# Off-diagonal SSD product in the mixers: 64-row matmuls on C and state halves, two-bank PSUM layout, moved evacuation and diagonal step

A Trainium2 kernel in raw Bass, reviewed for correctness before it was run.

## The reference

~~~python
import math
import jax, jax.numpy as jnp
from jax import lax
import numpy as np
D_MODEL = 1024
BATCH = 1
SEQ = 512
DEPTH = 1
DEC_BATCH = 1
DEC_SEQ = 1024
PAST_LEN = 128
N_HEADS_ATTN = 8
QK_NOPE_DIM = 64
QK_ROPE_DIM = 32
V_HEAD_DIM = 64
Q_LORA_RANK = 256
KV_LORA_RANK = 128
ROPE_THETA = 10000.0
Q_BLOCK = 128
D_ATTN = N_HEADS_ATTN * V_HEAD_DIM
N_HEADS_SSD = 8
SSD_HEAD_DIM = 64
D_SSD = N_HEADS_SSD * SSD_HEAD_DIM
SSD_GROUPS = 2
D_STATE = 64
D_CONV = 5
CHUNK = 128
CONV_DIM = D_SSD + 2 * SSD_GROUPS * D_STATE
D_MIX = D_ATTN + D_SSD
D_IN_PROJ = Q_LORA_RANK + KV_LORA_RANK + QK_ROPE_DIM + D_SSD + CONV_DIM + 2 * N_HEADS_SSD
N_EXPERTS = 16
CAPACITY_FACTOR = 2
D_EXPERT = 2048
N_MOD = 6
EPS = 1e-6
kernel_name = 'hymba_mla_ssd_ec_moe_encoder'
def _rms(x):
    xf = x.astype(jnp.float32)
    return xf * lax.rsqrt(jnp.mean(xf * xf, axis=-1, keepdims=True) + EPS)
def _rmsnorm(x, w):
    return (_rms(x) * w.astype(jnp.float32)).astype(x.dtype)
def _rope_tables(seq, dtype):
    pos = jnp.arange(seq, dtype=jnp.float32)
    inv = 1.0 / (ROPE_THETA ** (jnp.arange(0, QK_ROPE_DIM, 2, dtype=jnp.float32) / QK_ROPE_DIM))
    ang = pos[:, None] * inv[None, :]
    return jnp.cos(ang).astype(dtype), jnp.sin(ang).astype(dtype)
def _rope(x, cos, sin):
    x1, x2 = jnp.split(x, 2, axis=-1)
    return jnp.concatenate([x1 * cos - x2 * sin, x2 * cos + x1 * sin], axis=-1)
def _mla(cq, ckv, kr, q_norm_w, w_uq, kv_norm_w, w_ukv, attn_norm_w):
    b, s, _ = cq.shape
    cos, sin = _rope_tables(s, cq.dtype)
    q = (_rmsnorm(cq, q_norm_w) @ w_uq).reshape(b, s, N_HEADS_ATTN, QK_NOPE_DIM + QK_ROPE_DIM)
    q_nope, q_rope = jnp.split(q, [QK_NOPE_DIM], axis=-1)
    q_rope = _rope(q_rope, cos[:, None, :], sin[:, None, :])
    kv = (_rmsnorm(ckv, kv_norm_w) @ w_ukv).reshape(b, s, N_HEADS_ATTN, QK_NOPE_DIM + V_HEAD_DIM)
    k_nope, v = jnp.split(kv, [QK_NOPE_DIM], axis=-1)
    k_rope = _rope(kr, cos, sin)
    scale = (QK_NOPE_DIM + QK_ROPE_DIM) ** -0.5
    nb = s // Q_BLOCK
    def to_blocks(t):
        return jnp.moveaxis(t.reshape(b, nb, Q_BLOCK, N_HEADS_ATTN, t.shape[-1]), 1, 0)
    def attend(blk):
        qn, qr = blk
        sc = jnp.einsum('bqhd,bkhd->bhqk', qn, k_nope) + jnp.einsum('bqhr,bkr->bhqk', qr, k_rope)
        p = jax.nn.softmax(sc.astype(jnp.float32) * scale, axis=-1).astype(v.dtype)
        return jnp.einsum('bhqk,bkhd->bqhd', p, v)
    o = lax.map(attend, (to_blocks(q_nope), to_blocks(q_rope)))
    o = jnp.moveaxis(o, 0, 1).reshape(b, s, D_ATTN)
    return _rmsnorm(o, attn_norm_w)
def _dwconv(u, w, bias):
    out = lax.conv_general_dilated(u, w[:, None, :], window_strides=(1,),
                                   padding=[(D_CONV // 2, D_CONV // 2)],
                                   dimension_numbers=('NWC', 'WIO', 'NWC'),
                                   feature_group_count=u.shape[-1])
    return out + bias
def _ssd_scan(x, dt, a, bm, cm):
    b, l, nh, p = x.shape
    g, n = bm.shape[2], bm.shape[3]
    r = nh // g
    nc = l // CHUNK
    x = x.astype(jnp.float32).reshape(b, nc, CHUNK, g, r, p)
    dt = dt.reshape(b, nc, CHUNK, g, r)
    bm = bm.astype(jnp.float32).reshape(b, nc, CHUNK, g, n)
    cm = cm.astype(jnp.float32).reshape(b, nc, CHUNK, g, n)
    cs = jnp.cumsum(dt * a.reshape(g, r), axis=2)
    lower = jnp.tril(jnp.ones((CHUNK, CHUNK), bool))[None, None, :, :, None, None]
    seg = cs[:, :, :, None] - cs[:, :, None, :]
    decay_in = jnp.exp(jnp.where(lower, seg, -jnp.inf))
    cb = jnp.einsum('bcqgn,bcsgn->bcqsg', cm, bm)
    m = cb[..., None] * decay_in * dt[:, :, None]
    y_diag = jnp.einsum('bcqsgr,bcsgrp->bcqgrp', m, x)
    decay_out = jnp.exp(cs[:, :, -1:] - cs)
    states = jnp.einsum('bcsgn,bcsgr,bcsgrp->bcgrpn', bm, decay_out * dt, x)
    chunk_decay = jnp.exp(cs[:, :, -1])
    def step(carry, inp):
        st, dec = inp
        return carry * dec[..., None, None] + st, carry
    init = jnp.zeros((b, g, r, p, n), jnp.float32)
    _, s_in = lax.scan(step, init, (jnp.moveaxis(states, 1, 0), jnp.moveaxis(chunk_decay, 1, 0)))
    s_in = jnp.moveaxis(s_in, 0, 1)
    y_off = jnp.einsum('bcqgn,bcgrpn->bcqgrp', cm, s_in) * jnp.exp(cs)[..., None]
    return (y_diag + y_off).reshape(b, l, nh, p)
def _ssd_mixer(z, xbc, dt_raw, conv_w, conv_b, a_log, dt_bias, d_skip, ssd_norm_w):
    b, s, _ = z.shape
    f32 = jnp.float32
    xbc = jax.nn.silu(_dwconv(xbc, conv_w, conv_b))
    xs, bm, cm = jnp.split(xbc, [D_SSD, D_SSD + SSD_GROUPS * D_STATE], axis=-1)
    xh = xs.reshape(b, s, N_HEADS_SSD, SSD_HEAD_DIM)
    bm = bm.reshape(b, s, SSD_GROUPS, D_STATE)
    cm = cm.reshape(b, s, SSD_GROUPS, D_STATE)
    dt = jax.nn.softplus(dt_raw.astype(f32).reshape(b, s, 2, N_HEADS_SSD) + dt_bias.astype(f32))
    a = -jnp.exp(a_log.astype(f32))
    flip = lambda t: jnp.flip(t, axis=1)
    y_fwd = _ssd_scan(xh, dt[:, :, 0], a[0], bm, cm)
    y_bwd = flip(_ssd_scan(flip(xh), flip(dt[:, :, 1]), a[1], flip(bm), flip(cm)))
    y = y_fwd + y_bwd + d_skip.astype(f32)[:, None] * xh.astype(f32)
    y = y.reshape(b, s, D_SSD) * jax.nn.silu(z.astype(f32))
    y = _rms(y.reshape(b, s, SSD_GROUPS, D_SSD // SSD_GROUPS)).reshape(b, s, D_SSD)
    return (y * ssd_norm_w.astype(f32)).astype(z.dtype)
def _ec_moe(h, w_router, w_gate, w_up, w_down):
    b, s, d = h.shape
    t = b * s
    tok = h.reshape(t, d)
    aff = jax.nn.softmax((tok @ w_router).astype(jnp.float32), axis=-1)
    cap = max(1, CAPACITY_FACTOR * t // N_EXPERTS)
    gate, idx = lax.top_k(aff.T, cap)
    xe = tok[idx]
    hid = jax.nn.silu(jnp.einsum('ecd,edf->ecf', xe, w_gate)) * jnp.einsum('ecd,edf->ecf', xe, w_up)
    ye = jnp.einsum('ecf,efd->ecd', hid, w_down) * gate[..., None].astype(h.dtype)
    out = jnp.zeros_like(tok).at[idx.reshape(-1)].add(ye.reshape(-1, d))
    return out.reshape(b, s, d)
def _layer(x, c, w_ada, b_ada, norm1_w, w_in, q_norm_w, w_uq, kv_norm_w, w_ukv, attn_norm_w,
           conv_w, conv_b, a_log, dt_bias, d_skip, ssd_norm_w, w_out, norm2_w,
           w_router, w_gate, w_up, w_down):
    mod = jax.nn.silu(c) @ w_ada + b_ada
    sh1, sc1, g1, sh2, sc2, g2 = jnp.split(mod[:, None, :], N_MOD, axis=-1)
    h = _rmsnorm(x, norm1_w) * (1.0 + sc1) + sh1
    proj = h @ w_in
    offs = np.cumsum([Q_LORA_RANK, KV_LORA_RANK, QK_ROPE_DIM, D_SSD, CONV_DIM]).tolist()
    cq, ckv, kr, z, xbc, dt_raw = jnp.split(proj, offs, axis=-1)
    y_attn = _mla(cq, ckv, kr, q_norm_w, w_uq, kv_norm_w, w_ukv, attn_norm_w)
    y_ssd = _ssd_mixer(z, xbc, dt_raw, conv_w, conv_b, a_log, dt_bias, d_skip, ssd_norm_w)
    x = x + g1 * (jnp.concatenate([y_attn, y_ssd], axis=-1) @ w_out)
    h = _rmsnorm(x, norm2_w) * (1.0 + sc2) + sh2
    return x + g2 * _ec_moe(h, w_router, w_gate, w_up, w_down)
def setup_inputs(seed: int = 0) -> dict:
    key = jax.random.key(seed)
    ks = jax.random.split(key, 32)
    f32 = jnp.float32
    nrm = lambda k, shape, sc: jax.random.normal(k, shape, f32) * sc
    gain = lambda k, shape: 1.0 + 0.05 * jax.random.normal(k, shape, f32)
    L = DEPTH
    dt0 = jnp.exp(jax.random.uniform(ks[14], (L, 2, N_HEADS_SSD), f32, math.log(1e-3), math.log(1e-1)))
    return {
        'x_prompt': nrm(ks[0], (BATCH, SEQ, D_MODEL), 1.0),
        'x_sample': nrm(ks[1], (DEC_BATCH, DEC_SEQ, D_MODEL), 1.0),
        'c_prompt': nrm(ks[2], (BATCH, D_MODEL), 1.0),
        'c_sample': nrm(ks[3], (DEC_BATCH, D_MODEL), 1.0),
        'w_ada': nrm(ks[4], (L, D_MODEL, N_MOD * D_MODEL), 0.5 * D_MODEL ** -0.5),
        'b_ada': nrm(ks[5], (L, N_MOD * D_MODEL), 0.01),
        'norm1_w': gain(ks[6], (L, D_MODEL)),
        'w_in': nrm(ks[7], (L, D_MODEL, D_IN_PROJ), D_MODEL ** -0.5),
        'q_norm_w': gain(ks[8], (L, Q_LORA_RANK)),
        'w_uq': nrm(ks[9], (L, Q_LORA_RANK, N_HEADS_ATTN * (QK_NOPE_DIM + QK_ROPE_DIM)), Q_LORA_RANK ** -0.5),
        'kv_norm_w': gain(ks[10], (L, KV_LORA_RANK)),
        'w_ukv': nrm(ks[11], (L, KV_LORA_RANK, N_HEADS_ATTN * (QK_NOPE_DIM + V_HEAD_DIM)), KV_LORA_RANK ** -0.5),
        'attn_norm_w': gain(ks[12], (L, D_ATTN)),
        'conv_w': nrm(ks[13], (L, D_CONV, CONV_DIM), D_CONV ** -0.5),
        'conv_b': nrm(ks[15], (L, CONV_DIM), 0.01),
        'a_log': jnp.log(jax.random.uniform(ks[16], (L, 2, N_HEADS_SSD), f32, 1.0, 16.0)),
        'dt_bias': dt0 + jnp.log(-jnp.expm1(-dt0)),
        'd_skip': gain(ks[17], (L, N_HEADS_SSD)),
        'ssd_norm_w': gain(ks[18], (L, D_SSD)),
        'w_out': nrm(ks[19], (L, D_MIX, D_MODEL), D_MIX ** -0.5),
        'norm2_w': gain(ks[20], (L, D_MODEL)),
        'w_router': nrm(ks[21], (L, D_MODEL, N_EXPERTS), D_MODEL ** -0.5),
        'w_gate': nrm(ks[22], (L, N_EXPERTS, D_MODEL, D_EXPERT), D_MODEL ** -0.5),
        'w_up': nrm(ks[23], (L, N_EXPERTS, D_MODEL, D_EXPERT), D_MODEL ** -0.5),
        'w_down': nrm(ks[24], (L, N_EXPERTS, D_EXPERT, D_MODEL), D_EXPERT ** -0.5),
        'final_norm_w': gain(ks[25], (D_MODEL,)),
    }
def reference(x_prompt, x_sample, c_prompt, c_sample, w_ada, b_ada, norm1_w, w_in,
              q_norm_w, w_uq, kv_norm_w, w_ukv, attn_norm_w, conv_w, conv_b, a_log,
              dt_bias, d_skip, ssd_norm_w, w_out, norm2_w, w_router, w_gate, w_up,
              w_down, final_norm_w):
    layer_params = (w_ada, b_ada, norm1_w, w_in, q_norm_w, w_uq, kv_norm_w, w_ukv, attn_norm_w,
                    conv_w, conv_b, a_log, dt_bias, d_skip, ssd_norm_w, w_out, norm2_w,
                    w_router, w_gate, w_up, w_down)
    def trunk(x, c):
        for i in range(DEPTH):
            x = _layer(x, c, *[prm[i] for prm in layer_params])
        return _rmsnorm(x, final_norm_w)
    y_prompt = trunk(x_prompt, c_prompt)
    y_sample = trunk(x_sample, c_sample)
    return (y_prompt, y_sample)
_drawn_inputs = setup_inputs
def setup_inputs(seed=0):
    import zlib
    import numpy as np
    out = dict(_drawn_inputs(seed))
    spreads = {}
    factors = {'b_ada': 3.719,
     'norm1_w': 3.203,
     'q_norm_w': 8.0,
     'kv_norm_w': 4.241,
     'attn_norm_w': 5.35,
     'conv_b': 8.0,
     'd_skip': 148.817,
     'ssd_norm_w': 4.385,
     'norm2_w': 5.853}
    for name, (base, spread) in spreads.items():
        noise = np.random.default_rng([zlib.crc32(name.encode()), seed]).standard_normal(out[name].shape)
        drawn = base * np.exp(spread * noise) if base else spread * noise
        out[name] = __import__('jax').numpy.asarray(drawn.astype(out[name].dtype))
    for name, factor in factors.items():
        out[name] = (out[name] * factor).astype(out[name].dtype)
    return out
~~~

## The kernel before

This version passed the check below.

Parts that the change does not touch are left out, as marked.

~~~python
from contextlib import ExitStack
import concourse.bass as bass
from concourse import mybir
ALU = mybir.AluOpType
ACT = mybir.ActivationFunctionType
AX_X = mybir.AxisListType.X
F32 = mybir.dt.float32
U32 = mybir.dt.uint32
F32R = mybir.dt.float32r
P = 128
D = 1024
KD = D // P
T_OF = (512, 1024)
NT = sum(T_OF) // P
TILES = ((0, 4), (4, 12))
NH, DN, DR, DV = 8, 64, 32, 64
DQK = DN + DR
QL, KVL = 256, 128
NS, HP, DS = 8, 64, 64
DSSD = NS * HP
CONV = DSSD + 2 * 2 * DS
KC = CONV // P
TAPS = 5
NAT = QL + KVL + DR
Z0, X0, DT0 = NAT, NAT + DSSD, NAT + DSSD + CONV
DIN = DT0 + 2 * NS
NE, FE = 16, 2048
CAP = (64, 128)
EPS = 1e-6
SCALE = float(DQK) ** -0.5
SPANS = ((0, 2, 0), (2, 4, 0), (4, 10, 1), (10, 12, 1))
COLS = {}
# ... lines 33 to 37 left out
NCOL = _at
ROW_DTB, ROW_ALOG, ROW_D, NROW = 0, 16, 32, 40
M_ID, M_LE, M_GT, M_GE, M_LT, M_ONE = range(6)
D_CSF, D_CSB, D_OUTF, D_OUTB, D_TOT = range(5)
R_Z, R_XN, R_CB, R_CT, R_SF, R_SB = 0, 512, 1024, 1280, 1408, 1664
R_DT = 1920
RW = 1984
N_LATER = TILES[1][1] - TILES[1][0]
# ... lines 46 to 83 left out
class Core:
    def __init__(self, nc, ctx, io):
        self.nc, self.ctx, self.io = nc, ctx, io
        self.banks = ctx.enter_context(nc.psum_tensor("banks", [P, 8 * 512], F32))
# ... lines 88 to 106 left out
    def sbuf(self, name, shape, dtype=F32):
        return self.ctx.enter_context(self.nc.sbuf_tensor(name, shape, dtype))
    def small(self, name, shape, dtype=F32):
        return self.stage.enter_context(self.nc.sbuf_tensor(name, shape, dtype))
    def once(self, name, shape, dtype=F32):
        if name not in self.kept:
            self.kept[name] = self.small(name, shape, dtype)
        return self.kept[name]
    def sem(self, name):
        if name not in self.sems:
            self.sems[name] = self.nc.alloc_semaphore(name)
# ... lines 118 to 132 left out
    def dram(self, name, shape):
        return self.nc.dram_tensor(name, shape, F32, kind="Internal").ap()
# ... lines 135 to 151 left out
ARENA = 44032
A_KT, A_WUQ, A_V = 0, 8192, 9728
A_KN, A_JUNKM, A_MIXT = 13824, 15360, 15872
A_QN, A_CN, A_CT2, A_ROT = 17920, 19456, 20224, 20992
A_REC, A_CBDT, A_QT = 21504, 25472, 27520
A_KROT, A_MODT, A_E = 29568, 29824, 29952
A_LATER = 31168
A_SLAB = A_NAT = A_LATER
A_P, A_PT, A_O, A_Y, A_OT = 35264, 37312, 39360, 41408, 43456
SLABS = 4
# ... lines 162 to 182 left out
NPAIR = NT // 2
LATE_ODD = (NT - 3, NT - 1)
L_DT, L_Z, L_X = NAT, NAT + 16, NAT + 16 + DSSD
F_X, F_XB1, F_XC, F_XCT, F_XNAT, F_CB, F_XW, F_BN = 0, 2048, 3608, 5144, 6680, 7192, 7704, 8728
F_SOFT, F_W, F_NAT, F_Z, F_DOUT = 8984, 9176, 9216, 9632, 10144
F_SB, F_BTZ, F_CARRY, F_STEPS, F_DTR, F_APOS = 10240, 12032, 12544, 13056, 13312, 13376
F_KJUNK, F_KT4, F_KSS = F_XC, F_XC + 1024, F_XC + 768
F_FULL = 12096
F_SLAB, F_RAW_NZ, F_RAW_X = 2048, (10240, 2048, 3904), (6144, 10240)
FRONT = 13392
E_FULL, E_XB0 = 0, 1024
E_RAW_NZ, E_RAW_DT, E_MODT = 0, 1856, 1984
E_NAT, E_WUKV, E_CQ = 0, 640, 1664
E_SUMS, E_XT = 0, 768
EARLY = 2584
# ... lines 198 to 208 left out
class EarlyKeys:
# ... lines 210 to 260 left out
    def terms(self, pool, turns, d):
# ... lines 262 to 264 left out
        for part, steps in enumerate((kept["steps_high"][:].bitcast(F32), kept["steps_low"][:])):
            ins = self.nc.gpsimd.tensor_tensor(
                kept["decay_steps"][:, part, d], core.masks[:, (M_LE, M_GE)[d], :].unsqueeze(1).broadcast_to([P, NS, P]),
                steps[:, 0, 8 * d:8 * d + 8].unsqueeze(2).broadcast_to([P, NS, P]), ALU.mult)
        ins.then_inc((self.terms_f, self.terms_b)[d], 2 - d)
    def spread_dt(self, pool, d):
        ins = self.nc.gpsimd.tensor_tensor(
            self.cbdt[d], self.core.masks[:, (M_LE, M_GE)[d], :].unsqueeze(1).broadcast_to([P, NS, P]),
            self.dt[:, 8 * d:8 * d + 8].unsqueeze(2).broadcast_to([P, NS, P]), ALU.mult)
        if d:
            ins.then_inc(self.dt_spread, 1)
    def squares(self, act):
        act.wait_ge(self.sem("kv_in0"), 16)
# ... lines 278 to 403 left out
def inputs(core, A):
# ... lines 405 to 407 left out
    E = core.early
# ... lines 409 to 477 left out
    with nc.Block() as block:
# ... lines 479 to 1037 left out
        def _(pe):
# ... lines 1039 to 1092 left out
            def nat(t):
# ... lines 1094 to 1096 left out
                pe.wait_ge(nat_free, t)
                by_token(t, b_N[:, 0:L_Z], slice(0, L_Z)).then_inc(nat_mm, 1)
            def zed(t):
                pe.wait_ge(z_free, t)
                by_token(t, b_Z, slice(L_Z, L_X)).then_inc(z_mm, 1)
            def decays(q):
                if 0 <= q < NPAIR:
# ... lines 1104 to 1128 left out
            def chunk_state(t):
                if has(t):
# ... lines 1131 to 1134 left out
                    for d in range(2):
                        for grp in range(2):
                            mm = nc.tensor.matmul(b_S3[64 * grp:64 * grp + 64, 256 * d:256 * d + 256],
                                                  bn[t % 2][:, 64 * grp:64 * grp + 64], xw[:, d, 256 * grp:256 * grp + 256],
                                                  start=True, stop=True)
                    mm.then_inc(st_mm, 1)
# ... lines 1141 to 1216 left out
def keys(core, A):
# ... lines 1218 to 1269 left out
    def on_dve(dve):
        norm = dve_steps(dve)
        def take_kv(g, i, j):
# ... lines 1273 to 1275 left out
            ropes = core.rope[:, bass.ds(i, 1)].rearrange("p o s f -> p (o s f)")
            spread = [t.unsqueeze(1).broadcast_to([P, NH, 16]) for t in rot]
            nc.vector.tensor_tensor(rot[0], kr[:, 0:16], ropes[:, 0:16], ALU.mult)
            nc.vector.tensor_tensor(rot[1], kr[:, 16:32], ropes[:, 16:32], ALU.mult)
# ... lines 1280 to 1331 left out
def mixers(core, A, r, own_keys, ahead):
# ... lines 1333 to 1352 left out
    mix = [A.at(A_MIXT + 1024 * j, 8, P) for j in range(2)]
    tile = [A.at(A_REC + RW * j, RW) for j in range(2)]
    z, xnat, cb, ct = ([t[:, a:b] for t in tile] for a, b in ((R_Z, R_XN), (R_XN, R_CB), (R_CB, R_CT), (R_CT, R_SF)))
    st = [[t[:, R_SF + 256 * d:R_SF + 256 * d + 256] for d in range(2)] for t in tile]
    dt, dta, dec_f, dec_b = ([t[:, R_DT + 16 * n:R_DT + 16 * n + 16] for t in tile] for n in range(4))
    r_sum = core.once("decay_steps", [P, 2, 2, NS, P], F32R)
    turns_r = core.once("triangles", [P, 2, P], F32R)
    step_hi = core.once("steps_high", [P, 2, 16], F32R)
    step_lo = core.once("steps_low", [P, 2, 16])
    e = A.at(A_E, NS, P)
    cbdt, cbdt_b = A.at(A_CBDT, NS, P), A.at(A_CBDT + 1024, NS, P)
    y = A.at(A_Y, 4, DSSD)
    ctz = core.once("c_groups", [P, 2, P])
    q_ss, q_ln, q_rstd, o_ss, o_ln, o_rstd, top, bias, s_ss, s_ln, s_rstd = (
        core.once(f"mix_{n}", [P, 2]) for n in ("q_ss", "q_ln", "q_rstd", "o_ss", "o_ln", "o_rstd", "top", "bias",
                                                    "s_ss", "s_ln", "s_rstd"))
    total = core.once("att_total", [P, 2, NH])
    inv = core.once("att_inv", [P, 2, NH])
    heads = lambda t: t.rearrange("p (h e) -> p h e", h=NS)
    cq_in, tile_in, mix_out = ([sem(f"{n}{j}") for j in range(2)] for n in ("cq_in", "ssd_tile_in", "mix_stored"))
    q_rstd_done, cq_normed, cq_turned, cqT_done, q_mm, q_copied, q_roped, q_turned, qT_done = (
        sem(n) for n in ("q_rstd", "cq_normed", "cq_turned", "cqT_done", "q_mm", "q_copied", "q_roped", "q_turned", "qT_done"))
    scored, topped, biased, exped, p_turned, pT_act, pT_dve = (
        sem(n) for n in ("scored", "topped", "biased", "exped", "p_turned", "pT_act", "pT_dve"))
    valued, oT_copied, o_back, o_done, o_rstd_done, o_normed, o_turned, o_mixed = (
        sem(n) for n in ("valued", "oT_copied", "o_back", "o_done", "o_rstd", "o_normed", "o_turned", "o_mixed"))
    act_order, o_order, rope_order, inv_done = sem("q_act_order"), sem("att_o_order"), sem("att_rope_order"), sem("att_inv")
    terms_f, terms_b, seg_mm, e_done, m_done, dt_spread, ctz_done, cbdt_order, xd_done = (
        sem(n) for n in ("terms_f", "terms_b", "seg_mm", "seg_exp", "m_done", "dt_spread", "c_groups", "cb_dt_order", "xd_done"))
    off_mm, off_done, diag_mm, y_order, gated, y_sq, s_rstd_done, y_normed, y_turned, y_mixed = (
        sem(n) for n in ("off_mm", "off_done", "diag_mm", "y_order", "y_gated", "y_sumsq", "y_rstd", "y_normed", "y_turned", "y_mixed"))
    steps_high, steps_done = sem("triangles_and_steps_high"), sem("steps_split")
    pool_turns, dve_turns = sem("mix_pool_turns"), sem("mix_dve_turns")
    b_pT, b_oT, b_x, b_y = core.ps[4:8]
    b_pT2 = [core.ps[1], core.ps[3]]
    slab, slab_rows = A.at(A_SLAB, KD, 512), A.at(A_MODT, P)
    slab_in, late_mm, late_out, late_turned, late_done = (
        sem(n) for n in ("late_slab_in", "late_rows_mm", "late_rows_out", "late_turned", "late_cols"))
    w_ada = io["w_ada"][0].rearrange("(k p) n -> p k n", p=P)
    keys_act, keys_dve, keys_pe = own_keys
    stats_ahead, norm_ahead, turn_ahead, turned_ahead = ahead
    def tiles(eng, first, body, last):
        first()
        for j in range(2):
            body(lo + j, j, j, r == 1 or j == 1, True, True)
        if n_tiles > 4:
            with eng.Fori(1, n_tiles // 2 - 1) as turn:
# ... lines 1400 to 1403 left out
        last(hi - 1, 1)
    def after(i, more):
        return more or r == 0, i + 1 if more else 0
    def early(g):
        return isinstance(g, int) and g < 2
    def turn_of(g, j):
        return (g - j) * 8
    def on_sp(sp):
# ... lines 1412 to 1433 left out
        def first():
# ... lines 1435 to 1438 left out
            else:
# ... lines 1440 to 1443 left out
                load_tile(lo + 1, 1)
        def body(g, i, j, before, more, further):
            if further:
                load_cq(g + 2, j)
            if before:
                if after(i, more)[0]:
                    load_tile(g + 1, 1 - j)
                store(g - 1, 1 - j)
            if r and more:
                load_slab(i + 1)
        def last(g, j):
# ... lines 1455 to 1459 left out
    def on_act(act):
        def front(step, g, i, j):
            if step == Q_STATS:
# ... lines 1463 to 1469 left out
                nc.scalar.activation(q_rstd[:, j:j + 1], q_ln[:, j:j + 1], ACT.Exp, scale=-0.5).then_inc(q_rstd_done, 1)
            elif step == Q_TURN:
                act.wait_ge(cq_turned, g + 1)
                for k in range(2):
                    ins = nc.scalar.activation(cT[j][:, k, :], b_x[:, k * P:(k + 1) * P], ACT.Copy,
                                               scale=core.col("q_norm", k))
                ins.then_inc(cqT_done, 1)
            elif step in (Q_MM0, Q_MM1):
                part, h0, h1 = (0, 0, 5) if step == Q_MM0 else (1, 5, 8)
                act.wait_ge(q_mm, g * 2 + (part + 1))
                nc.scalar.activation(qn[j][:, h0:h1, :].rearrange("p h e -> p (h e)"),
                                     b_x[:, 0:(h1 - h0) * DQK], ACT.Copy).then_inc(q_copied, 1)
        def exps(g, h, j):
            act.wait_ge(biased, g * NH + (h + 1))
            nc.scalar.activation(prob[h % 2][:, 0:keys_n], core.banks[:, h % 2 * 1024:h % 2 * 1024 + keys_n],
                                 ACT.Exp, bias=bias[:, h % 2:h % 2 + 1], scale=SCALE,
                                 accum_out=total[:, j, h:h + 1]).then_inc(exped, 1)
# ... lines 1487 to 1497 left out
        def mix_o(g, j):
            act.wait_ge(o_turned, g + 1)
            nc.scalar.activation(mix[j][:, 0:4, :].rearrange("p c t -> p (c t)"), b_x, ACT.Copy).then_inc(o_mixed, 1)
        def seg_exp(g, grp):
            if grp == 0:
                act.wait_ge(diag_mm, g)
            act.wait_ge(seg_mm, g * 2 + (grp + 1))
            nc.scalar.activation(e[:, 4 * grp:4 * grp + 4, :], b_y.rearrange("p (h q) -> p h q", h=4),
                                 ACT.Exp).then_inc(e_done, 1)
        def y_stats(g):
            act.wait_ge(gated, g + 1)
            for grp in range(2):
                nc.scalar.activation(junk[:, 256 * grp:256 * grp + 256], y[:, 3, 256 * grp:256 * grp + 256],
                                     ACT.Square, accum_out=s_ss[:, grp:grp + 1]).then_inc(y_sq, 1)
            act.wait_ge(y_sq, g * 3 + 2)
            nc.scalar.activation(s_ln[:], s_ss[:], ACT.Ln, bias=core.eps[:, 0:1], scale=1.0 / 256).then_inc(y_sq, 1)
            act.wait_ge(y_sq, g * 3 + 3)
            nc.scalar.activation(s_rstd[:], s_ln[:], ACT.Exp, scale=-0.5).then_inc(s_rstd_done, 1)
        def mix_y(g, j):
            act.wait_ge(y_turned, g + 1)
            if not early(g):
                act.wait_ge(mix_out[j], turn_of(g, j))
            nc.scalar.activation(mix[j][:, 4:8, :].rearrange("p c t -> p (c t)"), b_y, ACT.Copy).then_inc(y_mixed, 1)
        def first():
            if r:
# ... lines 1523 to 1525 left out
            exps(lo, 0, 0)
        def body(g, i, j, before, more, further):
            follows, place = after(i, more)
            for h in range(NH):
                if before and h == 0:
# ... lines 1531 to 1535 left out
                if h < 2:
                    seg_exp(g, h)
                if h + 1 < NH:
                    exps(g, h + 1, j)
                elif more:
                    exps(g + 1, 0, 1 - j)
                if follows and h < 6:
                    front(h + 1, g + 1, place, 1 - j)
                if before and h == 2:
                    o_stats(g - 1, 1 - j)
                if not r and not more and h == 3:
                    for n in range(2):
                        stats_ahead(act, n)
# ... lines 1549 to 1552 left out
                if h == 7:
                    if not r and not more:
                        turned_ahead(act)
                    mix_y(g, j)
# ... lines 1557 to 1564 left out
    def on_dve(dve):
        def front(step, g, i, j):
            if step == Q_STATS:
                dve.wait_ge(q_rstd_done, g + 1)
                nc.vector.tensor_scalar(cn[j][:, 0:QL], cq[j], q_rstd[:, j:j + 1], None, ALU.mult).then_inc(cq_normed, 1)
            elif step == Q_ROPE:
                order = Order(dve, rope_order, g)
                dve.wait_ge(q_copied, g * 2 + 2)
                ropes = core.rope[:, bass.ds(i, 1)].rearrange("p o s f -> p (o s) f")
                cos, sin = (ropes[:, s:s + 1, :].broadcast_to([P, NH, 16]) for s in range(2))
                x1, x2 = qn[j][:, :, DN:DN + 16], qn[j][:, :, DN + 16:]
                rope(nc.vector, order.link, x1, x2, x1, x2, cos, sin, rot).then_inc(q_roped, 1)
            elif step in (Q_T0, Q_T1):
                part = step - Q_T0
                dve.wait_ge(q_turned, g * 2 + (part + 1))
                nc.vector.tensor_copy(qT[j][0:DQK, 4 * part:4 * part + 4, :],
                                      b_x[0:DQK, :].rearrange("p (h t) -> p h t", h=4)).then_inc(qT_done, 1)
        def tops(g, h):
            dve.wait_ge(scored, g * NH + (h + 1))
            nc.vector.tensor_reduce(top[:, h % 2:h % 2 + 1], core.banks[:, h % 2 * 1024:h % 2 * 1024 + keys_n],
                                    AX_X, ALU.max).then_inc(topped, 1)
            dve.wait_ge(topped, g * NH + (h + 1))
            nc.vector.tensor_scalar(bias[:, h % 2:h % 2 + 1], top[:, h % 2:h % 2 + 1], -SCALE, None,
                                    ALU.mult).then_inc(biased, 1)
        def steps(g, j):
            dve.wait_ge(tile_in[j], turn_of(g, j) + 16)
            if not early(g):
                dve.wait_ge(terms_b, g - 1)
            nc.vector.tensor_copy(step_hi[:, j], dta[j]).then_inc(steps_high, 1)
            dve.wait_ge(steps_high, g + 3)
            nc.vector.tensor_tensor(step_lo[:, j], dta[j], step_hi[:, j].bitcast(F32), ALU.subtract).then_inc(steps_done, 1)
        def terms(g, j, part):
            dve.wait_ge(steps_done, g + 1)
            dve.wait_ge(seg_mm, g * 2)
            nc.vector.tensor_tensor(r_sum[:, part, 0], core.masks[:, M_LE, :].unsqueeze(1).broadcast_to([P, NS, P]),
                                    (step_hi[:].bitcast(F32), step_lo[:])[part][:, j, 0:8].unsqueeze(2)
                                    .broadcast_to([P, NS, P]), ALU.mult).then_inc(terms_f, 1)
        def join_dt(g):
            dve.wait_ge(dt_spread, g * 2 + 1)
            nc.vector.tensor_tensor(cbdt, cbdt, cbdt_b, ALU.add).then_inc(cbdt_order, 1)
        def c_groups(g, j):
            dve.wait_ge(tile_in[j], turn_of(g, j) + 16)
            nc.vector.tensor_copy(ctz[0:64, 0, :], ct[j][0:64, :])
            nc.vector.tensor_copy(ctz[64:128, 1, :], ct[j][64:128, :]).then_inc(ctz_done, 1)
            dve.wait_ge(cbdt_order, g * 2 + 1)
            by_group = cbdt.rearrange("p (a h) q -> p a h q", a=2)
            nc.vector.tensor_tensor(by_group, by_group, cb[j].rearrange("p (a q) -> p a q", a=2).unsqueeze(2)
                                    .broadcast_to([P, 2, 4, P]), ALU.mult).then_inc(cbdt_order, 1)
        def weights(g, grp):
            if grp == 0:
                dve.wait_ge(cbdt_order, g * 2 + 2)
            dve.wait_ge(e_done, g * 2 + (grp + 1))
            part = e[:, 4 * grp:4 * grp + 4, :]
            nc.vector.tensor_tensor(part, part, cbdt[:, 4 * grp:4 * grp + 4, :], ALU.mult).then_inc(m_done, 1)
        def take_off(g, j, d):
            if not r and isinstance(g, int) and g == 0 and d == 0:
                dve.wait_ge(sem("ssd_sb_out1"), 16)
            dve.wait_ge(off_mm, g * 2 + (d + 1))
            nc.vector.tensor_tensor(
                heads(y[:, d]), heads((b_y, b_x)[d]),
                (dec_f, dec_b)[d][j][:, 8 * d:8 * d + 8].unsqueeze(2).broadcast_to([P, NS, HP]),
                ALU.mult).then_inc(off_done, 1)
        def add_off(g):
            dve.wait_ge(off_done, g * 2 + 2)
            nc.vector.tensor_tensor(y[:, 0], y[:, 0], y[:, 1], ALU.add).then_inc(y_order, 1)
        def add_skip(g):
            dve.wait_ge(y_order, g * 3 + 1)
            dve.wait_ge(xd_done, g + 1)
            nc.vector.tensor_tensor(y[:, 0], y[:, 0], y[:, 2], ALU.add).then_inc(y_order, 1)
        def gate(g, j):
            dve.wait_ge(diag_mm, g + 1)
            dve.wait_ge(y_order, g * 3 + 2)
            nc.vector.tensor_tensor(y[:, 0], y[:, 0], b_y, ALU.add).then_inc(y_order, 1)
            dve.wait_ge(y_order, g * 3 + 3)
            nc.vector.tensor_tensor(y[:, 3], y[:, 0], z[j], ALU.mult).then_inc(gated, 1)
        def norm_y(g):
            dve.wait_ge(s_rstd_done, g + 1)
            for grp in range(2):
                ins = nc.vector.tensor_scalar(y[:, 0, 256 * grp:256 * grp + 256], y[:, 3, 256 * grp:256 * grp + 256],
                                              s_rstd[:, grp:grp + 1], None, ALU.mult)
            ins.then_inc(y_normed, 1)
        def divide(g, j):
            nc.vector.reciprocal(inv[:, j], total[:, j]).then_inc(inv_done, 1)
            dve.wait_ge(o_back, g + 1)
            dve.wait_ge(inv_done, g + 1)
            nc.vector.tensor_tensor(heads(o[j][:, 0]), heads(b_oT), inv[:, j].unsqueeze(2).broadcast_to([P, NH, DV]),
                                    ALU.mult).then_inc(o_done, 1)
        def norm_o(g, j):
            dve.wait_ge(o_rstd_done, g + 1)
            nc.vector.tensor_scalar(o[j][:, 1], o[j][:, 0], o_rstd[:, j:j + 1], None, ALU.mult).then_inc(o_normed, 1)
        def late_rows(n):
            dve.wait_ge(late_mm, n + 1)
            nc.vector.tensor_copy(slab_rows, b_x[:, 3 * P:4 * P]).then_inc(late_out, 1)
        def late_columns(n):
            dve.wait_ge(late_turned, n + 1)
            return mod_columns(nc, core, b_x[:, 2 * P:3 * P], n + 4).then_inc(late_done, 1)
        def first():
            if r:
                keys_dve(dve)
            else:
                nc.vector.memset(ctz[0:64, 1, :], 0.0)
                nc.vector.memset(ctz[64:128, 0, :], 0.0)
                for d in range(2):
                    nc.vector.tensor_copy(turns_r[:, d], core.masks[:, (M_GT, M_LT)[d], :]).then_inc(steps_high, 1)
            tops(lo, 0)
            if not r:
                front(Q_STATS, lo + 1, 1, 1)
                join_dt(lo)
        def body(g, i, j, before, more, further):
            follows, place = after(i, more)
            for h in range(NH):
                if h == 0:
                    c_groups(g, j)
                if before and h == 1:
                    divide(g - 1, 1 - j)
                if h in (1, 2):
                    weights(g, h - 1)
                if h == 3:
                    take_off(g, j, 0)
                if before and h == 4:
                    norm_o(g - 1, 1 - j)
                if h + 1 < NH:
                    tops(g, h + 1)
                elif more:
                    tops(g + 1, 0)
                if h == 3:
                    take_off(g, j, 1)
                if not r and not more and h == 7:
                    for n in range(2):
                        norm_ahead(dve, n)
                if h == 7:
                    norm_y(g)
                dve.wait_ge(p_turned, g * 2 * NH + (2 * h + 2))
                nc.vector.tensor_copy(probT[h % 2][:, half:nkt, :],
                                      b_pT2[h % 2][:, 0:half * P].rearrange("p (k q) -> p k q", k=half)
                                      ).then_inc(pT_dve, 1)
                if follows and h < 6:
                    front(h + 1, g + 1, place, 1 - j)
                if follows and h == 2:
                    steps(g + 1, 1 - j)
                if follows and h == 3:
                    terms(g + 1, 1 - j, 0)
                if follows and h == 7:
                    terms(g + 1, 1 - j, 1)
                if h == 4:
                    add_off(g)
                    add_skip(g)
                if h == 5:
                    gate(g, j)
                if follows and h == 6:
                    join_dt(g + 1)
                if further and h == 7:
# ... lines 1717 to 1729 left out
    def on_pe(pe):
        def front(step, g, i, j):
            if step == Q_TURN:
# ... lines 1733 to 1739 left out
                for k in range(2):
                    mm = nc.tensor.transpose(b_x[:, k * P:(k + 1) * P], cn[j][:, k * P:(k + 1) * P], core.ident)
                mm.then_inc(cq_turned, 1)
            elif step in (Q_MM0, Q_MM1):
                part, h0, h1 = (0, 0, 5) if step == Q_MM0 else (1, 5, 8)
                if part:
# ... lines 1746 to 1748 left out
                for k in range(2):
                    mm = nc.tensor.matmul(b_x[:, 0:(h1 - h0) * DQK], cT[j][:, k, :],
                                          wuq[:, k, h0 * DQK:h1 * DQK], start=(k == 0), stop=(k == 1))
                mm.then_inc(q_mm, 1)
            elif step in (Q_T0, Q_T1):
                part = step - Q_T0
                if part:
# ... lines 1756 to 1758 left out
                for h in range(4):
                    mm = nc.tensor.transpose(b_x[0:DQK, h * P:(h + 1) * P], qn[j][:, 4 * part + h, :], core.ident)
                mm.then_inc(q_turned, 1)
        def scores(g, h, j):
            if h == 0:
                pe.wait_ge(qT_done, g * 2 + 2)
            for k0 in range(0, keys_n, 512):
                if k0 and not (isinstance(g, int) and g == lo and h < 2):
                    pe.wait_ge(pT_dve, g * NH + (h - 1))
                mm = nc.tensor.matmul(core.banks[:, h % 2 * 1024 + k0:h % 2 * 1024 + k0 + 512],
                                      qT[j][0:DQK, h, :], kT[0:DQK, h, k0:k0 + 512], start=True, stop=True)
            mm.then_inc(scored, 1)
        def turn_p(g, h, part):
            if not part:
                pe.wait_ge(exped, g * NH + (h + 1))
                if not (isinstance(g, int) and g == 0 and h == 0):
                    pe.wait_ge(pT_act, g * NH + h)
            elif keys_n == 512 and not (isinstance(g, int) and g == 0 and h < 2):
                pe.wait_ge(pT_dve, g * NH + (h - 1))
            for k in range(half):
# ... lines 1779 to 1789 left out
        def back_o(g):
# ... lines 1791 to 1793 left out
            mm.then_inc(o_back, 1)
        def turn_o(g, j, more):
            pe.wait_ge(o_normed, g + 1)
            if more:
                pe.wait_ge(qT_done, g * 2 + 6)
            for c in range(4):
                mm = nc.tensor.transpose(b_x[:, c * P:(c + 1) * P], o[j][:, 1, c * P:(c + 1) * P], core.ident)
            mm.then_inc(o_turned, 1)
        def seg(g, grp, behind):
            pe.wait_ge(terms_f, g * 2 + 2)
            pe.wait_ge(terms_b, g + 1)
            if grp:
                pe.wait_ge(e_done, g * 2 + 1)
            elif behind is not None:
                pe.wait_ge(y_mixed, behind + 1)
            for d in range(2):
                for part in range(2):
                    mm = nc.tensor.matmul(b_y, turns_r[:, d, :],
                                          r_sum[:, part, d, 4 * grp:4 * grp + 4, :].rearrange("p h q -> p (h q)"),
                                          start=d + part == 0, stop=d + part == 2)
            mm.then_inc(seg_mm, 1)
        def off(g, j, d, more):
            if d == 0:
                pe.wait_ge(e_done, g * 2 + 2)
                pe.wait_ge(ctz_done, g + 1)
            elif more:
                pe.wait_ge(q_copied, g * 2 + 4)
            else:
                pe.wait_ge(o_mixed, g - 1)
            for grp in range(2):
                mm = nc.tensor.matmul((b_y, b_x)[d][:, 256 * grp:256 * grp + 256], ctz[:, grp, :], st[j][d],
                                      start=True, stop=True)
            mm.then_inc(off_mm, 1)
        def late_products(n):
            pe.wait_ge(slab_in, n * 16 + 16)
            for k in range(KD):
                for q in range(4):
                    mm = nc.tensor.matmul(b_x[32 * q:32 * q + 2, 3 * P:4 * P], core.silu_c[:, k, :],
                                          slab[:, k, P * q:P * q + P], start=(k == 0), stop=(k == KD - 1))
            mm.then_inc(late_mm, 1)
        def late_turn(n):
            pe.wait_ge(late_out, n + 1)
            nc.tensor.transpose(b_x[:, 2 * P:3 * P], slab_rows, core.ident).then_inc(late_turned, 1)
        def diag(g, j):
            pe.wait_ge(m_done, g * 2 + 2)
            pe.wait_ge(off_done, g * 2 + 2)
            for h in range(NS):
                mm = nc.tensor.matmul(b_y[:, h * HP:(h + 1) * HP], e[:, h, :], xnat[j][:, h * HP:(h + 1) * HP],
                                      start=True, stop=True)
            mm.then_inc(diag_mm, 1)
        def turn_y(g):
            pe.wait_ge(y_normed, g + 1)
            for c in range(4):
                mm = nc.tensor.transpose(b_y[:, c * P:(c + 1) * P], y[:, 0, c * P:(c + 1) * P], core.ident)
            mm.then_inc(y_turned, 1)
        def first():
# ... lines 1850 to 1857 left out
        def body(g, i, j, before, more, further):
            follows, place = after(i, more)
            for h in range(NH):
                if h + 1 < NH:
                    scores(g, h + 1, j)
                elif more:
                    scores(g + 1, 0, 1 - j)
                if before and h == 0:
                    if not (r and isinstance(i, int) and i == 0):
                        values(g - 1, 3).then_inc(valued, 1)
                elif h in (2, 4, 6):
                    if before and h == 2:
                        pe.wait_ge(o_done, g)
                    values(g, h // 2 - 1)
                turn_p(g, h, 0)
                if h < 2:
                    seg(g, h, g - 1 if before or r else None)
                if h == 3:
                    off(g, j, 1, follows)
                if follows and h < 6:
                    front(h + 1, g + 1, place, 1 - j)
                turn_p(g, h, 1)
                if before and h == 0:
                    back_o(g - 1)
                if h == 2:
                    off(g, j, 0, follows)
                if h == 3:
                    diag(g, j)
                if before and h == 6:
                    turn_o(g - 1, 1 - j, follows)
                if h == 7:
                    if r:
                        pe.wait_ge(o_mixed, g)
                        if not (isinstance(i, int) and i == 0):
                            late_turn(i - 1)
                        late_products(i)
                    if not r and not more:
                        turn_ahead(pe)
                    turn_y(g)
        def last(g, j):
# ... lines 1898 to 1908 left out
    def on_pool(pool):
        def terms(g, j):
            wait_apart(pool, steps_done, g + 1, pool_turns)
            wait_apart(pool, seg_mm, g * 2, pool_turns)
            for part, steps in enumerate((step_hi[:].bitcast(F32), step_lo[:])):
                ins = nc.gpsimd.tensor_tensor(r_sum[:, part, 1], core.masks[:, M_GE, :].unsqueeze(1).broadcast_to([P, NS, P]),
                                              steps[:, j, 8:16].unsqueeze(2).broadcast_to([P, NS, P]), ALU.mult)
            ins.then_inc(terms_b, 1)
        def spread_dt(g, j, d):
            nc.gpsimd.tensor_tensor((cbdt, cbdt_b)[d], core.masks[:, (M_LE, M_GE)[d], :].unsqueeze(1).broadcast_to([P, NS, P]),
                                    dt[j][:, 8 * d:8 * d + 8].unsqueeze(2).broadcast_to([P, NS, P]),
                                    ALU.mult).then_inc(dt_spread, 1)
        def body(g, i, j, before, more, further):
            wait_apart(pool, gated, g, pool_turns)
            if not r and isinstance(g, int) and g == 0:
                wait_apart(pool, sem("ssd_sb_out1"), 16, pool_turns)
            nc.gpsimd.tensor_tensor(heads(y[:, 2]), heads(xnat[j]),
                                    core.rows[:, ROW_D:ROW_D + 8].unsqueeze(2).broadcast_to([P, NS, HP]),
                                    ALU.mult).then_inc(xd_done, 1)
            if after(i, more)[0]:
                terms(g + 1, 1 - j)
                wait_apart(pool, diag_mm, g + 1, pool_turns)
# ... lines 1931 to 1964 left out
A_WO, A_MT, A_WR = 0, 9216, 10240
A_LOG = 10496
A_OX = 11776
A_GROW = A_OX + 9216
A_AFF = A_GROW + 2048
A_RANK = A_AFF + 1024
OUT = A_RANK + 6 * 128
def aff_rows(A, n):
    return A.at(A_AFF + 512 * n, 512)
def row_of(nc, bank, columns, k, request, ident):
    return nc.tensor.matmul(bank[:, k % 4 * P:(k % 4 + 1) * P], columns.broadcast_to([P, P]), ident,
                            start=True, stop=True)
def output(core, A):
# ... lines 1978 to 2304 left out
CT = sum(CAP)
SPLIT = ((1, 0, CAP[1]), (0, CAP[1], CT))
FS = FE // 512
UNITS = [(kind, fc) for fc in range(4) for kind in (0, 1)] + [(2, fc) for fc in range(4)]
NU = len(UNITS)
PAIRS = [(kind, half) for half in range(2) for kind in (0, 1)] + [(2, 0), (2, 1)]
E_WEIGHT, E_IOTA, E_SLOT = E_XT, E_XT + 1024, E_XT + 1152
E_STAT = E_XT + 1168
BY_ACT = (1, 3, 5, 7)
LEAD, LEAD_HIGH = 8, 10
BEFORE_LOW, BEFORE_HIGH = 3, 6
def experts(core, A):
# ... lines 2317 to 2341 left out
    STEPS = 4 * FS
# ... lines 2343 to 2777 left out
SHARED = 8192
AFTER_INPUTS = ("w_ukv_in", "w_uq_in", "cq_in0", "cq_in1", "ssd_tile_in0", "ssd_sb_out0", "ssd_sb_out1",
# ... lines 2780 to 2782 left out
AFTER_ATTEND = ("mix_stored0", "mix_stored1", "mixed_in0", *(f"w_out_in{k}" for k in range(8)))
def encoder_layer(nc, io):
    with ExitStack() as ctx:
        core = Core(nc, ctx, io)
        def run(stages, *sizes):
            with ExitStack() as memory:
                parts = [(memory.enter_context(nc.sbuf_tensor(f"arena_{stages[0].__name__}", [P, size], F32)), size)
# ... lines 2790 to 2793 left out
        with ExitStack() as both:
            core.early = Arena((both.enter_context(nc.sbuf_tensor("h_or_keys_or_sums", [P, EARLY], F32)), EARLY))
            with ExitStack() as first:
                core.h_parts = [first.enter_context(nc.sbuf_tensor(f"h_parts{b}", [P, KD, 2, 256], F32R)) for b in range(2)]
                core.w_in = [first.enter_context(nc.sbuf_tensor(f"w_in_{n}", [P, KD, DIN], F32R)) for n in ("high", "low")]
            shared = (both.enter_context(nc.sbuf_tensor("keys_or_w_out", [P, SHARED], F32)), SHARED)
            with ExitStack() as weights:
                lasting = [shared, (weights.enter_context(nc.sbuf_tensor("attention", [P, A_LATER - SHARED], F32)), A_LATER - SHARED)]
                core.kept = {name: weights.enter_context(nc.sbuf_tensor(name, shape, dtype)) for name, shape, dtype in (
# ... lines 2803 to 2812 left out
_BIG = ["x_prompt", "x_sample", "w_ada", "w_in", "w_uq", "w_ukv", "w_out", "w_router", "w_gate", "w_up", "w_down"]
_OUTS = [("y_prompt", (1, 512, 1024)), ("y_sample", (1, 1024, 1024))]
# ... lines 2815 to 2831 left out
def kernel(**inputs):
# ... lines 2833 to 2838 left out
    io = {n: nc.dram_tensor(n, a.shape, mybir.dt.from_np(a.dtype), kind="ExternalInput").ap() for n, a in arrays.items()}
    for name, shape in _OUTS:
        io[name] = nc.dram_tensor(name, shape, F32, kind="ExternalOutput").ap()
# ... lines 2842 to 2845 left out
~~~

## The change

The change drops the zero-padded copy of C (`ctz`) that let one 128-row matmul serve a single SSD group. Each group now multiplies its own 64 partitions of `ct` by the same 64 partitions of the state, with group 0 writing bank 6 and group 1 bank 7, so different row tiles never share a bank. Both directions are issued together at head 3. They are evacuated by two vector instructions that read across the two banks, and the diagonal product moves to head 4, after that evacuation.

~~~diff
--- before.py
+++ after.py
@@ -1361,9 +1361,8 @@
     step_lo = core.once("steps_low", [P, 2, 16])
     e = A.at(A_E, NS, P)
     cbdt, cbdt_b = A.at(A_CBDT, NS, P), A.at(A_CBDT + 1024, NS, P)
     y = A.at(A_Y, 4, DSSD)
-    ctz = core.once("c_groups", [P, 2, P])
     q_ss, q_ln, q_rstd, o_ss, o_ln, o_rstd, top, bias, s_ss, s_ln, s_rstd = (
         core.once(f"mix_{n}", [P, 2]) for n in ("q_ss", "q_ln", "q_rstd", "o_ss", "o_ln", "o_rstd", "top", "bias",
                                                     "s_ss", "s_ln", "s_rstd"))
     total = core.once("att_total", [P, 2, NH])
@@ -1376,15 +1375,16 @@
         sem(n) for n in ("scored", "topped", "biased", "exped", "p_turned", "pT_act", "pT_dve"))
     valued, oT_copied, o_back, o_done, o_rstd_done, o_normed, o_turned, o_mixed = (
         sem(n) for n in ("valued", "oT_copied", "o_back", "o_done", "o_rstd", "o_normed", "o_turned", "o_mixed"))
     act_order, o_order, rope_order, inv_done = sem("q_act_order"), sem("att_o_order"), sem("att_rope_order"), sem("att_inv")
-    terms_f, terms_b, seg_mm, e_done, m_done, dt_spread, ctz_done, cbdt_order, xd_done = (
-        sem(n) for n in ("terms_f", "terms_b", "seg_mm", "seg_exp", "m_done", "dt_spread", "c_groups", "cb_dt_order", "xd_done"))
+    terms_f, terms_b, seg_mm, e_done, m_done, dt_spread, cbdt_order, xd_done = (
+        sem(n) for n in ("terms_f", "terms_b", "seg_mm", "seg_exp", "m_done", "dt_spread", "cb_dt_order", "xd_done"))
     off_mm, off_done, diag_mm, y_order, gated, y_sq, s_rstd_done, y_normed, y_turned, y_mixed = (
         sem(n) for n in ("off_mm", "off_done", "diag_mm", "y_order", "y_gated", "y_sumsq", "y_rstd", "y_normed", "y_turned", "y_mixed"))
     steps_high, steps_done = sem("triangles_and_steps_high"), sem("steps_split")
     pool_turns, dve_turns = sem("mix_pool_turns"), sem("mix_dve_turns")
     b_pT, b_oT, b_x, b_y = core.ps[4:8]
+    b_xy = core.banks[:, 6 * 512:8 * 512].rearrange("p (a c) -> p a c", a=2)
     b_pT2 = [core.ps[1], core.ps[3]]
     slab, slab_rows = A.at(A_SLAB, KD, 512), A.at(A_MODT, P)
     slab_in, late_mm, late_out, late_turned, late_done = (
         sem(n) for n in ("late_slab_in", "late_rows_mm", "late_rows_out", "late_turned", "late_cols"))
@@ -1601,12 +1601,10 @@
                                     .broadcast_to([P, NS, P]), ALU.mult).then_inc(terms_f, 1)
         def join_dt(g):
             dve.wait_ge(dt_spread, g * 2 + 1)
             nc.vector.tensor_tensor(cbdt, cbdt, cbdt_b, ALU.add).then_inc(cbdt_order, 1)
-        def c_groups(g, j):
+        def cb_groups(g, j):
             dve.wait_ge(tile_in[j], turn_of(g, j) + 16)
-            nc.vector.tensor_copy(ctz[0:64, 0, :], ct[j][0:64, :])
-            nc.vector.tensor_copy(ctz[64:128, 1, :], ct[j][64:128, :]).then_inc(ctz_done, 1)
             dve.wait_ge(cbdt_order, g * 2 + 1)
             by_group = cbdt.rearrange("p (a h) q -> p a h q", a=2)
             nc.vector.tensor_tensor(by_group, by_group, cb[j].rearrange("p (a q) -> p a q", a=2).unsqueeze(2)
                                     .broadcast_to([P, 2, 4, P]), ALU.mult).then_inc(cbdt_order, 1)
@@ -1618,13 +1616,14 @@
             nc.vector.tensor_tensor(part, part, cbdt[:, 4 * grp:4 * grp + 4, :], ALU.mult).then_inc(m_done, 1)
         def take_off(g, j, d):
             if not r and isinstance(g, int) and g == 0 and d == 0:
                 dve.wait_ge(sem("ssd_sb_out1"), 16)
-            dve.wait_ge(off_mm, g * 2 + (d + 1))
+            dve.wait_ge(off_mm, g * 2 + 2)
             nc.vector.tensor_tensor(
-                heads(y[:, d]), heads((b_y, b_x)[d]),
-                (dec_f, dec_b)[d][j][:, 8 * d:8 * d + 8].unsqueeze(2).broadcast_to([P, NS, HP]),
-                ALU.mult).then_inc(off_done, 1)
+                y[:, d].rearrange("p (a h e) -> p a h e", a=2, h=4),
+                b_xy[:, :, 256 * d:256 * d + 256].rearrange("p a (h e) -> p a h e", h=4),
+                (dec_f, dec_b)[d][j][:, 8 * d:8 * d + 8].rearrange("p (a h) -> p a h", a=2).unsqueeze(3)
+                .broadcast_to([P, 2, 4, HP]), ALU.mult).then_inc(off_done, 1)
         def add_off(g):
             dve.wait_ge(off_done, g * 2 + 2)
             nc.vector.tensor_tensor(y[:, 0], y[:, 0], y[:, 1], ALU.add).then_inc(y_order, 1)
         def add_skip(g):
@@ -1661,10 +1660,8 @@
         def first():
             if r:
                 keys_dve(dve)
             else:
-                nc.vector.memset(ctz[0:64, 1, :], 0.0)
-                nc.vector.memset(ctz[64:128, 0, :], 0.0)
                 for d in range(2):
                     nc.vector.tensor_copy(turns_r[:, d], core.masks[:, (M_GT, M_LT)[d], :]).then_inc(steps_high, 1)
             tops(lo, 0)
             if not r:
@@ -1673,23 +1670,19 @@
         def body(g, i, j, before, more, further):
             follows, place = after(i, more)
             for h in range(NH):
                 if h == 0:
-                    c_groups(g, j)
+                    cb_groups(g, j)
                 if before and h == 1:
                     divide(g - 1, 1 - j)
                 if h in (1, 2):
                     weights(g, h - 1)
-                if h == 3:
-                    take_off(g, j, 0)
                 if before and h == 4:
                     norm_o(g - 1, 1 - j)
                 if h + 1 < NH:
                     tops(g, h + 1)
                 elif more:
                     tops(g + 1, 0)
-                if h == 3:
-                    take_off(g, j, 1)
                 if not r and not more and h == 7:
                     for n in range(2):
                         norm_ahead(dve, n)
                 if h == 7:
@@ -1697,8 +1690,11 @@
                 dve.wait_ge(p_turned, g * 2 * NH + (2 * h + 2))
                 nc.vector.tensor_copy(probT[h % 2][:, half:nkt, :],
                                       b_pT2[h % 2][:, 0:half * P].rearrange("p (k q) -> p k q", k=half)
                                       ).then_inc(pT_dve, 1)
+                if h == 3:
+                    take_off(g, j, 0)
+                    take_off(g, j, 1)
                 if follows and h < 6:
                     front(h + 1, g + 1, place, 1 - j)
                 if follows and h == 2:
                     steps(g + 1, 1 - j)
@@ -1811,20 +1807,21 @@
                     mm = nc.tensor.matmul(b_y, turns_r[:, d, :],
                                           r_sum[:, part, d, 4 * grp:4 * grp + 4, :].rearrange("p h q -> p (h q)"),
                                           start=d + part == 0, stop=d + part == 2)
             mm.then_inc(seg_mm, 1)
-        def off(g, j, d, more):
-            if d == 0:
-                pe.wait_ge(e_done, g * 2 + 2)
-                pe.wait_ge(ctz_done, g + 1)
-            elif more:
+        def off(g, j, more):
+            pe.wait_ge(e_done, g * 2 + 2)
+            pe.wait_ge(cbdt_order, g * 2 + 2)
+            if more:
                 pe.wait_ge(q_copied, g * 2 + 4)
             else:
                 pe.wait_ge(o_mixed, g - 1)
-            for grp in range(2):
-                mm = nc.tensor.matmul((b_y, b_x)[d][:, 256 * grp:256 * grp + 256], ctz[:, grp, :], st[j][d],
-                                      start=True, stop=True)
-            mm.then_inc(off_mm, 1)
+            for d in range(2):
+                for grp in range(2):
+                    states = slice(64 * grp, 64 * grp + 64)
+                    mm = nc.tensor.matmul(b_xy[:, grp, 256 * d:256 * d + 256], ct[j][states, :], st[j][d][states, :],
+                                          start=True, stop=True)
+                mm.then_inc(off_mm, 1)
         def late_products(n):
             pe.wait_ge(slab_in, n * 16 + 16)
             for k in range(KD):
                 for q in range(4):
@@ -1872,18 +1869,16 @@
                 turn_p(g, h, 0)
                 if h < 2:
                     seg(g, h, g - 1 if before or r else None)
                 if h == 3:
-                    off(g, j, 1, follows)
+                    off(g, j, follows)
+                if h == 4:
+                    diag(g, j)
                 if follows and h < 6:
                     front(h + 1, g + 1, place, 1 - j)
                 turn_p(g, h, 1)
                 if before and h == 0:
                     back_o(g - 1)
-                if h == 2:
-                    off(g, j, 0, follows)
-                if h == 3:
-                    diag(g, j)
                 if before and h == 6:
                     turn_o(g - 1, 1 - j, follows)
                 if h == 7:
                     if r:
~~~

## The check

The check is the build for the chip, then a run in the instruction-level simulator with its race detector on. The run must end, and the outputs must be finite and agree with the reference within bounds. The ways it can end:

A. it passes
B. a data race: two accesses to the same memory (SBUF, PSUM or DRAM) that nothing orders, a PSUM bank conflict among them
C. a semaphore race: a wait that different increments can meet, or an increment or clear that is not ordered with a wait and can change what the wait sees
D. deadlock or hang: instructions wait on each other for ever, whether the build finds the cycle, the simulator stops, or the run times out
E. NaN or inf turns up in an output or on the way
F. wrong values: finite, but they differ from the reference by more than the check allows
G. a read of memory that was never written or still holds another tile's data, or an access out of bounds
H. the build refuses the kernel: no space, an operand or instruction that the hardware rules do not allow, or a check of the builder such as low-precision accumulation
I. the chip stops the program with an error

## The review, before the run

**Layout.** `ctz[:, grp, :]` held `ct` on partitions 64·grp to 64·grp+63 and zeros elsewhere. Contracting only `states` on `ct[j]` and `st[j][d]` therefore gives the same sum.
- Group `grp`, direction `d` lands at `b_xy[:, grp, 256*d:256*d+256]`. `take_off` reads `b_xy[:, :, 256*d:...]` as (a, h, e) into `y[:, d]` as (a h e), with decay index 8d+4a+h. All three agree.
- Each operand has three free dimensions, as the existing `by_group` product does.
- Only one tensor input is in PSUM. Reads across two banks already occur in `tops` for r=1.

**Matmul legality and banks.** Both operands start at partition 0 or 64, with K=64 and M=128, all fp32.
- The Trainium skill's page "PSUM — Partial Sum Buffer" says different row tiles must not write one bank × quadrant at once. Rows 0–63 go only to bank 6 and rows 64–127 only to bank 7.
- Every matmul has `start=True, stop=True`. Clearing a bank's written bits for d=1 leaves d=0's data intact, as the eight matmuls of `diag` already rely on.

**Bank 7 (`b_y`).** `off` waits `e_done` ≥ 2g+2, so both `seg_exp` reads are over. The next writer is `diag`, which waits `off_done` ≥ 2g+2, after both evacuations. Then come `gate`, `turn_y` and `mix_y`, and the next `seg` waits `y_mixed`.

**Bank 6 (`b_x`).** The write stays at head 3 with the old guards: `q_copied` ≥ 2g+4, or `o_mixed` ≥ g−1 on the last sample tile. The old d=1 product also covered all 512 columns.
- The late-modulation columns therefore see the same hazard as before.
- The next writer is the Q_T0 transpose at head 4. `diag` precedes it in PE order, so `off_done` covers it.
- On the tile with no follower, the next writer is `turn_o` at head 6.

**PE against DVE in these banks.** Both `take_off` calls wait `off_mm` ≥ 2g+2, so d=0 is not read while PE still writes d=1 into the same banks. Between `off` and `diag`, PE runs only score, value and `turn_p` work, which uses other banks.

**Loaded tile.** PE now reads `ct` directly. It waits `cbdt_order` ≥ 2g+2.
- `join_dt` and `cb_groups` each add one per tile, both on DVE, so that value means `cb_groups(g)` has finished.
- `cb_groups` still waits `tile_in[j]`, so the load is ordered before PE's reads of `ct` and `st`.
- Reload of the slot is in elided code. PE was already a reader through `st` and `xnat`, and the `ct` read precedes `diag` and so `gated`. Any guard that covers `z` or `xnat` covers `ct`.

**`y` reuse.** `off` follows `seg(g)`, which follows `y_mixed` of the previous tile, so `turn_y` has finished reading `y[:, 0]`. The `ssd_sb_out1` wait remains on the first `take_off` of tile 0.

**Counts.** `off_mm` and `off_done` still rise by two per tile and `diag_mm` by one. No shown wait on `ctz_done` survives.

**Deadlock.** At head 3, PE `off` needs DVE head 0 and ACT heads 1 and 2, then issues `turn_p(g,3,1)`.
- DVE takes that, copies `probT`, and then evacuates.
- At head 4, PE's `scores(g,5)`, `values(g,1)` and `turn_p(g,4,0)` need only DVE work placed before `take_off`, plus ACT exps and `probT` copies.
- `diag` then needs `take_off`. DVE's head-4 wait on `turn_p(g,4,1)` comes after that in its own program.
- `gate` at head 5 and Pool's `diag_mm` wait feeding `join_dt` at head 6 stay downstream. No cycle.

**Memory.** Removing 256 words per partition shifts the small tensors lower in the stage. `y` at arena offset 41408−31168 = 10240 coincides with `F_SB`, hence the store wait. If `ctz` was stage-allocated, the small tensors lie above offset 12864, past `F_SB`. They move into space that `ctz` was already writing early.

**Least trust:** the row-tiled fp32 matmul at partition 64, which has no precedent in the code shown, and then the elided slot-reload guard.

A 88%, B 5%, C 1%, D 2%, E 0.5%, F 1%, G 0.5%, H 1.5%, I 0.5%

Forecast: A.

## The result

The version passed the check. It also gave the right result on a Trainium2 chip.

## Why

The sum is unchanged. The old `ctz[:, grp, :]` carried group `grp`'s 64 rows of `ct` and zeros in the other 64, so half of each 128-row product was zero. The new product takes `ct[j][states, :]` against `st[j][d][states, :]` and drops only those zeros. The column maps agree: `b_xy[:, grp, 256 * d:256 * d + 256]` is written, and `take_off` reads the same columns as (a, h, e), with the decay split the same way.

**Two row tiles.** The groups start at partitions 0 and 64, so their matmuls occupy different row groups and may overlap. The Trainium skill's page "PSUM — Partial Sum Buffer" forbids different row tiles from writing one bank and quadrant at once. Group 0 writes only bank 6 and group 1 only bank 7. Keeping the old placement, `(b_y, b_x)[d][:, 256 * grp:...]`, would have put both row tiles into one bank (not run).

**Evacuation against PE.** Each direction now occupies columns of both banks, so reading direction 0 while direction 1 is being written would touch the same banks from two engines. `dve.wait_ge(off_mm, g * 2 + 2)` stops this, since `off` adds one per direction. Leaving the old `g * 2 + (d + 1)` would have let the first read start one increment too soon (not run).

**The banks' next writers.** `diag` waits `pe.wait_ge(off_done, g * 2 + 2)` before it writes bank 7. At head 4 `diag` stands ahead of `front` in PE's code, so that wait also protects bank 6 from the next q work. By the count of steps this is the Q_T0 transpose; the step constants are among the lines left out. Issuing that transpose ahead of `diag` would have lost the visible order (not run).

**The banks' earlier readers.** For bank 7, `e_done` at 2g+2 makes `off` wait for both `seg_exp` reads. For bank 6, the old waits on `q_copied` and `o_mixed` remain, and the old direction-1 product covered the same 512 columns at the same head.

**The loaded tile.** PE waits `pe.wait_ge(cbdt_order, g * 2 + 2)` where it used to wait `ctz_done`. `join_dt` and `cb_groups` each add one per tile, both in DVE's order, so this value is `cb_groups(g)`. That function still starts with the wait on `tile_in[j]`, so PE's reads of `ct` and `st` follow the load. A wait for 2g+1 would have been met by `join_dt(g)`. For later tiles that call stands behind `steps(g)`, which waits for the same load, but for tile 0 the call in `first` has no shown wait on `tile_in` (not run).

**No cycle.** In PE's head 3, `off` stands before `turn_p(g, 3, 1)`. In DVE's head 3, the wait on `p_turned` stands before the `probT` copy, and `take_off` after it. PE's `diag` comes at head 4, after `turn_p(g, 3, 1)`, so these waits close no loop. Had `diag` stood between `off` and `turn_p(g, 3, 1)`, it would have waited for `take_off`, which stands behind a wait for that same turn: a cycle (not run).

**Not settled.** The guard on reloading a tile slot is in lines left out. PE now reads `ct` later than DVE did, and the clean race check is what shows that the guard covers it. The runs also do not show whether the two row tiles overlapped in time.

## On a chip

Nothing shown says whether the simulator models row tiles that overlap in time; the skill's PSUM page says that on hardware two of them writing one bank and quadrant raise a collision or give silently wrong sums rather than stalling. The code answers with one bank per row tile, and the right result on a Trainium2 chip agrees, though nothing shown measures the overlap.

## The review in hindsight

The forecast of A was right. The deciding steps were the bank-by-bank account ("Rows 0–63 go only to bank 6 and rows 64–127 only to bank 7"), the stronger wait on `off_mm`, and the count showing that `cbdt_order` at 2g+2 means `cb_groups(g)`. The head-3 and head-4 ordering of PE against DVE was also worked out correctly.

One step was weaker than the rest. The memory paragraph rests on "If `ctz` was stage-allocated" and reasons about where small tensors land, which the printed lines do not fix. The pass confirms the outcome but not that placement. The two places of least trust, the fp32 matmul starting at partition 64 and the slot-reload guard, were fairly named as open, and both held.

## What to carry to other kernels

When a zero-padded matmul is replaced by row-tiled ones, give each row tile its own PSUM bank, because different row tiles may not write one bank and quadrant together. When a result's layout moves so that each read spans banks still being filled, raise the reader's wait to the last write into those banks. When a copy is removed, find which remaining semaphore still carries the load's order to the new direct reader, and count its increments per trip.
